# One trunk layer: gated linear attention, pooling, spatial gating, gated convolutional FFN

A Trainium2 kernel in Tile, and a series of changes to it. Each change is traced through the code, then its result is given.

The kernel first computes the attention, pooling and gating branches tile by tile, and then runs the feed-forward layer over `BLOCKS`, each made of two halves of at most `CW` columns. Float32 operands are split into a high and a low `F32R` part, and three matmuls per product add up in PSUM. Small generators held in `Pipe` heaps spread the work of the other engines between the matmuls, while tile tags with fixed `bufs` hand out SBUF and PSUM slots and tracked reads and writes produce the waits between engines. In the last part of a block `ffn2` adds each product into `x2` and `sqadd` sums the squares of the columns into an `acc` tile. `finish`, or `last_norm` for half 0 of the final block, turns these sums into 1/rms, multiplies by the `V_NF` gain and stores `x2` to `yT`.

## The inputs

The reference program's inputs, by name, type and shape:

~~~text
x_prompt: float32 [1, 256, 1024]
x_sample: float32 [1, 2048, 1024]
norm1_g: float32 [1, 1024]
w_in: float32 [1, 1024, 2336]
gla_gate_w2: float32 [1, 2, 16, 256]
gla_gate_b: float32 [1, 2, 256]
gla_norm_g: float32 [1, 512]
sgu_ln_g: float32 [1, 256]
sgu_ln_b: float32 [1, 256]
sgu_w: float32 [1, 4, 128, 128]
sgu_b: float32 [1, 4, 128]
pool_w: float32 [1, 4, 64, 64]
pool_scale: float32 [1, 256]
w_o: float32 [1, 1024, 1024]
norm2_g: float32 [1, 1024]
w_ffn_in: float32 [1, 1024, 5632]
conv_w: float32 [1, 3, 2816]
conv_b: float32 [1, 2816]
w_ffn_out: float32 [1, 2816, 1024]
norm_f: float32 [1024]
~~~

## The kernel

This version passes the check below. Parts that the changes do not touch are left out, as marked.

~~~python
import heapq
from contextlib import ExitStack
import numpy as np
import concourse.bass as bass
import concourse.tile as tile
from concourse import mybir
from concourse._compat import with_exitstack
F32 = mybir.dt.float32
F32R = mybir.dt.float32r
U8 = mybir.dt.uint8
AF = mybir.ActivationFunctionType
ALU = mybir.AluOpType
PSUM = bass.MemoryType.PSUM
DRAM = bass.MemoryType.DRAM
P = 128
D = 1024
KD = D // P
S_SAMPLE = 2048
S_PROMPT = 256
T = S_SAMPLE + S_PROMPT
NT = T // P
DFF = 2816
NJ = DFF // P
EPS = 1e-6
W1C = 1312
W2C = 1024
NRAW = 4
NAO = 10
NSR = 3
NT1 = 6
NRG = 3
NX = 4
AB = dict(acc=2, sq=1, hh=2, rb=1)
HG = 4
FG = (8, 3, 6, 16, 5, 2)
FF = (3, 2, 4, 3, 1, 0)
# ... lines 37 to 40 left out
HP = (5, 3, 3, 3)
HL = (2, 2)
BM = (12, 9, 1, 6, 3)
MAN = ("DVE", "Activation", "Pool", "SP")
G1 = (0, 512, 896, 1312)
PARTS = (4, 3, 3, 4, 4, 4)
NU = max(PARTS)
CW = 292
C_ID = 0
C_TF = 128
C_TB = 256
C_MF = 384
C_MB = 512
C_CI = 640
C_IW = 642
C_EL = 644
C_ER = 660
C_N = 676
V_G1 = 0
V_SO = 8
V_G2 = 16
V_NF = 24
V_SB = 32
V_CW = 36
V_CB = V_CW + 3 * NJ
V_N = V_CB + NJ
CH = 288
BLOCKS = [
# ... lines 69 to 72 left out
SUPERS = [(12, 4), (8, 4), (16, 2), (4, 4), (0, 4)]
class Pipe:
    def __init__(self):
        self.pos, self.n, self.heap = 0, 0, []
    def add(self, gen, delay=0):
        self.n += 1
        heapq.heappush(self.heap, (self.pos + delay, self.n, gen))
    def step(self):
        at, n, gen = heapq.heappop(self.heap)
        try:
            d = next(gen)
        except StopIteration:
            return
        heapq.heappush(self.heap, (max(at, self.pos) + d, n, gen))
    def tick(self):
        self.pos += 1
        while self.heap and self.heap[0][0] <= self.pos:
            self.step()
    def flush(self):
        while self.heap:
            self.step()
@with_exitstack
def trunk(ctx: ExitStack, tc: tile.TileContext, xT, wa, wb, gw2, gb, rows, wsT, plw, wo, w1, w2, vec, cst, yT):
    nc = tc.nc
    V, SC, GP, TE, SY = nc.vector, nc.scalar, nc.gpsimd, nc.tensor, nc.sync
    const = ctx.enter_context(tc.tile_pool(name="const", bufs=1))
    rawp = ctx.enter_context(tc.tile_pool(name="rawp", bufs=NRAW, side="right"))
    psp = ctx.enter_context(tc.tile_pool(name="psp", bufs=1, space=PSUM))
    dr = ctx.enter_context(tc.tile_pool(name="dr", bufs=1, space=DRAM))
    ctx.enter_context(tc.manual_schedule(engines={mybir.EngineType.PE}))
    def ps(name):
        return psp.tile([P, 512], F32, tag="ps", name=name, bufs=5)
    def pmt(name):
        return psp.tile([P, 512], F32, tag="pm", name=name, bufs=3)
    def rawt(name):
        return rawp.tile([P, 1024], F32, tag="raw", name=name)
    d_q = [dr.tile([P, 512], F32, name=f"dq{i}") for i in range(NT)]
    d_o = [dr.tile([P, 512], F32, name=f"do{i}") for i in range(NT)]
    d_e = [dr.tile([P, 512], F32, name=f"de{i}") for i in range(NT)]
    d_c = [dr.tile([P, 2, 2, P], F32, name=f"dc{i}") for i in range(NT)]
    d_w = [dr.tile([P, KD, P], F32, name=f"dw{c}") for c in range(KD)]
    d_x = {s: dr.tile([P, KD, n * P], F32, name=f"dx{s}") for s, n in SUPERS}
    d_h = {s: dr.tile([P, KD, n * P], F32, name=f"dh{s}") for s, n in SUPERS[:2]}
    d_b = {(b, kk): dr.tile([P, 7, CW], F32, name=f"db{b}_{kk}") for b in range(1, len(BLOCKS)) for kk in range(4)}
    cs = const.tile([P, C_N], F32, name="cs")
    vc = const.tile([P, V_N], F32, name="vc")
    ident = cs[:, C_ID:C_ID + P]
    tri = const.tile([P, 2, P], F32R, name="tri")
    msk = const.tile([P, 2, P], U8, name="msk")
    ones = const.tile([P, P], F32, name="ones")
    V.memset(ones, 1.0)
    mhalf = const.tile([P, 8], F32, name="mhalf")
    V.memset(mhalf, -0.5)
    rr = const.tile([P, NT], F32, name="rr")
    rh = const.tile([P, NT], F32, name="rh")
    cc = const.tile([P, NT, 4], F32, name="cc")
    r2 = const.tile([P, NT], F32, name="r2")
    def split(hi, lo, src, scale=None, eng=None):
        if scale is None:
            SC.activation(hi, src, AF.Copy)
            (eng or V).tensor_tensor(out=lo, in0=src, in1=hi.bitcast(F32), op=ALU.subtract)
        else:
            SC.activation(hi, src, AF.Copy, scale=scale)
            V.scalar_tensor_tensor(out=lo, in0=src, scalar=scale, in1=hi.bitcast(F32),
                                   op0=ALU.mult, op1=ALU.subtract)
    def mm3(out, lh, ll, rhs_h, rhs_l, first, last):
        TE.matmul(out, lh, rhs_h, start=first, stop=False)
        TE.matmul(out, lh, rhs_l, start=False, stop=False)
        TE.matmul(out, ll, rhs_h, start=False, stop=last)
# ... lines 142 to 146 left out
    def pool(name, bufs, side=None):
        return tc.alloc_tile_pool(name=name, bufs=bufs, side=side, reuse_waits="tile")
    xpool = pool("xpool", 2)
    if True:
# ... lines 151 to 154 left out
        wh = [wp.tile([P, 2, W1C], F32R, name=f"wk{k}") for k in range(KD)]
        XW = 16 + P
        PAD = 8
        xs, post = {}, {}
        def load1(i):
            xt = xpool.tile([P, KD, P], F32, tag="xt", name="xt")
            SY.dma_start(out=xt, in_=xT[i])
            xs[i] = [xt]
        def prep1(i):
            xt = xs[i][0]
            xh = xpool.tile([P, KD, P], F32R, tag="xh", name="xh")
            xl = xpool.tile([P, KD, P], F32R, tag="xl", name="xl")
            split(xh, xl, xt)
            sq = sp.tile([P, KD, P], F32, tag="sq", name="sq", bufs=1)
            SC.activation(sq, xt, AF.Square)
            GP.tensor_tensor(out=sq[:, 0:4], in0=sq[:, 0:4], in1=sq[:, 4:8], op=ALU.add)
            GP.tensor_tensor(out=sq[:, 0:2], in0=sq[:, 0:2], in1=sq[:, 2:4], op=ALU.add)
            GP.tensor_tensor(out=sq[:, 0], in0=sq[:, 0], in1=sq[:, 1], op=ALU.add)
            xs[i] = (xh, xl, sq)
# ... lines 174 to 196 left out
        zw = sp.tile([98, 512], F32R, name="zw", bufs=1)
        SC.activation(zw, zr[:, 0:512], AF.Copy)
        V.tensor_tensor(out=zw[32:64], in0=zr[32:64, 0:512], in1=zw[32:64].bitcast(F32), op=ALU.subtract)
        zl = sp.tile([98, 512], F32R, tag="qd", name="zl", bufs=1)
        V.tensor_tensor(out=zl[96:98], in0=zr[96:98, 0:512], in1=zw[96:98].bitcast(F32), op=ALU.subtract)
        SY.dma_start(out=zw[97:98].bitcast(F32), in_=zl[97:98].bitcast(F32))
        pw = sp.tile([P, 2, P], F32, name="pw", bufs=1)
        SY.dma_start(out=pw, in_=plw)
        NZ = 2
        af = [sp.tile([P, 512], F32, name=f"af{i}", bufs=1) for i in range(NZ)]
        ab = [sp.tile([P, 512], F32, name=f"ab{i}", bufs=1) for i in range(NZ)]
        for t_ in af + ab:
            GP.memset(t_, 0.0)
        lrs = [sp.tile([98, P], F32R, name=f"lrs{i}", bufs=1) for i in range(NZ)]
        for t_ in lrs:
            GP.memset(t_[96:98].bitcast(F32), 1.0)
        def stat1(i):
            pss = ps("pss")
            TE.matmul(pss[:, 0:1], xs[i][2][:, 0], ones[:, 0:1], start=True, stop=True)
            ms = sp.tile([P, 1], F32, tag="ms", name="ms")
            V.tensor_scalar(out=ms, in0=pss[:, 0:1], scalar1=1.0 / D, scalar2=EPS, op0=ALU.mult, op1=ALU.add)
            GP.tensor_tensor(out=rr[:, i:i + 1], in0=ms, in1=mhalf[:, 0:1], op=ALU.pow)
            GP.tensor_scalar(out=rh[:, i:i + 1], in0=rr[:, i:i + 1], scalar1=0.5, scalar2=None, op0=ALU.mult)
        def evac1(i, p1, pm, g):
            c0, c1 = G1[g], G1[g + 1]
            SC.activation(p1[:, c0:c1], pm[g][:, 0:c1 - c0], AF.Copy, scale=rr[:, i:i + 1])
        def main1(tiles):
            p1 = {i: sp.tile([P, W1C], F32, tag="p1", name="p1", bufs=3) for i in tiles}
            pm = {i: [(ps if n else pmt)(f"pm{g}") for g in range(3)] for n, i in enumerate(tiles)}
            def mm(i, k, g):
                xh, xl, _ = xs[i]
                c0, c1 = G1[g], G1[g + 1]
                mm3(pm[i][g][:, 0:c1 - c0], xh[:, k], xl[:, k], wh[k][:, 0, c0:c1], wh[k][:, 1, c0:c1], k == 0, k == KD - 1)
                pipe.tick()
# ... lines 231 to 253 left out
        def post1(i, p1):
# ... lines 255 to 259 left out
            lr3 = sp.tile([P, 3, 32], F32, tag="lr3", name="lr3", bufs=1)
# ... lines 261 to 268 left out
            xp = sp.tile([P, 2, 2 * PAD + P], F32, tag="xp", name="xp", bufs=3)
# ... lines 270 to 273 left out
            e1 = sp.tile([P, 512], F32, tag="e1", name="e1", bufs=1)
# ... lines 275 to 277 left out
            la = sp.tile([P, 512], F32, tag="la", name="la", bufs=1)
            V.scalar_tensor_tensor(out=la, in0=pz, scalar=0.0, in1=e1, op0=ALU.min, op1=ALU.subtract)
            lah = sp.tile([P, 512], F32R, tag="lah", name="lah", bufs=1)
            lal = sp.tile([P, 512], F32R, tag="lal", name="lal", bufs=1)
# ... lines 282 to 303 left out
            qd = sp.tile([P, 512], F32, tag="qd", name="qd", bufs=1)
            kd = sp.tile([P, 512], F32, tag="kd", name="kd", bufs=1)
            SC.activation(qd, pg, AF.Exp)
            SC.activation(kd, pg, AF.Exp, scale=-1.0)
            ee = sp.tile([P, 4, 2], F32, tag="ee", name="ee")
# ... lines 309 to 322 left out
            qT = sp.tile([P, 512], F32, tag="qT", name="qT")
            kT = sp.tile([P, 512], F32, tag="kT", name="kT", bufs=1)
# ... lines 325 to 331 left out
            if not last_of:
                nx = sp.tile([P, 512], F32, tag="sx", name="sx")
# ... lines 334 to 352 left out
            at = sp.tile([P, 512], F32, tag="at", name="at", bufs=1)
# ... lines 354 to 358 left out
            os_ = sp.tile([P, 512], F32, tag="os", name="os", bufs=1)
            SC.activation(os_, po, AF.Copy)
            GP.dma_start(out=d_o[i], in_=os_)
        def pool_tile(i, xp, first, last):
            W = 2 * PAD + P
            s2 = sp.tile([P, 2, W], F32, tag="s2", name="s2", bufs=1)
            s4 = sp.tile([P, 2, W], F32, tag="s4", name="s4", bufs=1)
            s8 = sp.tile([P, W], F32, tag="s8", name="s8", bufs=1)
            s16 = sp.tile([P, W], F32, tag="s16", name="s16", bufs=1)
# ... lines 368 to 371 left out
            dd = sp.tile([P, 2, P], F32, tag="dd", name="dd", bufs=1)
# ... lines 373 to 382 left out
            co = sp.tile([P, 2, 2, P], F32R, tag="co", name="co", bufs=1)
# ... lines 384 to 414 left out
    if True:
# ... lines 416 to 419 left out
        wh = [wp.tile([P, 2, W2C], F32R, name=f"vk{k}") for k in range(KD)]
        ws = wp.tile([P, 4, P], F32, name="ws")
        rw = wp.tile([P, 512], F32, name="rw")
        xs, ld = {}, {}
        ready = pipe.pos + 34
        def hold(d):
            return max(d, ready - pipe.pos)
        def load2(i):
            xt = xpool.tile([P, KD, P], F32, tag="xt", name="xt2")
            SY.dma_start(out=xt, in_=xT[i])
            first_of, last_of = i in (0, 16), i in (15, 17)
            sl = sp2.tile([P, 512], F32, tag="sl", name="sl", bufs=3)
# ... lines 432 to 439 left out
            qT = sp2.tile([P, 512], F32, tag="qT", name="qT2")
            SY.dma_start(out=qT, in_=d_q[i])
            oi = sp2.tile([P, 512], F32, tag="oi", name="oi")
            SY.dma_start(out=oi, in_=d_o[i])
            xh = xpool.tile([P, KD, P], F32R, tag="xh", name="xh2")
            xl = xpool.tile([P, KD, P], F32R, tag="xl", name="xl2")
# ... lines 446 to 454 left out
        def gla2(i, box):
# ... lines 456 to 460 left out
            sq = sp2.tile([P, 512], F32, tag="sq", name="sq2", bufs=1)
            SC.activation(sq, oi, AF.Square)
            so = sp2.tile([P, 4], F32, tag="so", name="so")
# ... lines 464 to 470 left out
        def sgu2(i, pm, get, t0):
            uv = sp2.tile([P, 512], F32, tag="uv", name="uv")
            SC.activation(uv, pm, AF.Gelu_apprx_tanh, scale=rr[:, i:i + 1])
            bs = sp2.tile([P, 8], F32, tag="bs", name="bs")
            V.bn_stats(out=bs[:, 0:6], in_=uv[:, 256:512])
            mv = sp2.tile([P, 2], F32, tag="mv", name="mv")
# ... lines 477 to 479 left out
            vn = sp2.tile([P, 256], F32, tag="vn", name="vn")
# ... lines 481 to 498 left out
        def gate2(i, pm, box, get, t0):
            oi, so = ld[i][2], box["so"]
            th = sp2.tile([P, 512], F32, tag="th", name="th")
# ... lines 502 to 512 left out
        def pool2(i, get, t0):
            mh, ml = get()
            SY.dma_start(out=mh[:, 6:8, t0:t0 + P].bitcast(F32), in_=d_c[i][:, 0])
            SY.dma_start(out=ml[:, 6:8, t0:t0 + P].bitcast(F32), in_=d_c[i][:, 1])
            return
            yield
# ... lines 519 to 524 left out
            def mm(k, g):
                mm3(pm[g], xh[:, k], xl[:, k], wh[k][:, 0, g * 512:(g + 1) * 512], wh[k][:, 1, g * 512:(g + 1) * 512],
                    k == 0, k == KD - 1)
                hpipe.tick()
                pipe.tick()
# ... lines 530 to 541 left out
        def wo_load(c):
            raws = []
            for a in range(2):
                rv = box2["acc"].tile([P, 4, P], F32, tag="wr", name="wr", bufs=2)
                SY.dma_start(out=rv, in_=d_w[c][:, 4 * a:4 * a + 4])
                raws.append(rv)
            oh = box2["o"].tile([P, KD, P], F32R, tag="oh", name="oh")
            ol = box2["o"].tile([P, KD, P], F32R, tag="ol", name="ol")
            return raws, oh, ol
        def wo_split(w, a):
            raws, oh, ol = w
            split(oh[:, 4 * a:4 * a + 4], ol[:, 4 * a:4 * a + 4], raws[a])
        def xr_load(s, m, c):
            xr = box2["o"].tile([P, 4, P], F32, tag="xr", name="xr")
            SY.dma_start(out=xr[:, 0:m], in_=xT[s:s + m, :, c].rearrange("i p t -> p i t"))
            return xr
        def stat2(s, m, acc, alloc):
            pn = ps("pn2")
            for q in range(m):
# ... lines 561 to 570 left out
        def hmake(alloc):
            while hjobs:
# ... lines 573 to 593 left out
                hjobs.pop(0)
        def store(dst, src):
            SY.dma_start(out=dst, in_=src)
            return
            yield
        def out2(s, m, get, between=None):
# ... lines 600 to 602 left out
            alloc = atmp if between else lambda name: box2["acc"].tile([P, 256], F32, tag=name, name=name, bufs=AB[name])
# ... lines 604 to 635 left out
        def getter(s):
            def get():
                if "o" not in box2:
                    s1p.release()
                    box2["acc"] = pool("accp", 2, "right")
                    box2["o"] = pool("s2o", 2, "right")
                if s not in box2:
                    box2[s] = tuple(box2["o"].tile([P, KD, 512], F32R, tag=f"m{a}", name=f"m{a}", bufs=1) for a in "hl")
                return box2[s]
            return get
# ... lines 646 to 670 left out
    with tc.manual_schedule(engines={getattr(mybir.EngineType, n) for n in MAN}):
# ... lines 672 to 674 left out
        def tmp(name):
            return fu.tile([P, CW], F32, tag="t", name=name, bufs=NT1)
        def xtmp(name):
            return ft.tile([P, 2, CW], F32, tag="x", name=name, bufs=NX)
        def atmp(name):
            if name in ("acc", "rb"):
                return ft.tile([P, CW], F32, tag="ac", name=name, bufs=2)
            return ft.tile([P, CW], F32, tag="sq", name=name, bufs=2)
        def begin(gen):
            pipe.add(gen, next(gen))
        def cols_of(segs):
            col, out = 0, []
            for (base, S, s0, n) in segs:
                out.append((col, base, S, s0 - 1, s0 + n + 1))
                col += n + 2
            return col, out
        def load_cols(dst, segs, ks, src):
            for (col, base, S, lo, hi) in cols_of(segs)[1]:
                if lo < 0:
                    zero(dst[:, :, col:col + 1])
                if hi > S:
                    zero(dst[:, :, col + hi - 1 - lo:col + hi - lo])
                for s, m in SUPERS:
                    a, e = max(lo, s * P - base, 0), min(hi, (s + m) * P - base, S)
                    if a < e:
                        o = base - s * P
                        SY.dma_start(out=dst[:, :, col + a - lo:col + e - lo], in_=src[s][:, ks, o + a:o + e])
        def zero(ap):
            GP.memset(ap, 0.0)
        def width_of(blk):
            return max(cols_of(segs)[0] for segs in blk)
        def load_pair(blk, q, kk, src):
            w, segs = width_of(blk), blk[q]
            t = xtmp("xs")
            n = cols_of(segs)[0]
            if n < w:
                zero(t[:, :, n:w])
            load_cols(t, segs, slice(kk, kk + 5, 4), src)
            return t[:, :, 0:w]
        BP = dict(B11=(0, 0), B21=(0, 1), T3=(1, 0), B22=(1, 1), T1=(2, 0), T2=(2, 1), T4=(3, 0))
        PAIRS = ((0, V), (2, V), (1, GP), (3, GP))
        def btiles():
            return [fb.tile([P, 2, 2 if p < 3 else 1, 4, CW], F32R, tag=f"B{p}", name=f"B{p}") for p in range(4)]
        def hprep(blk, box):
            w = box["w"] = width_of(blk)
            B = box["B"] = btiles()
            xs = {0: [load_pair(blk, q, 0, d_h) for q in range(2)]}
            yield 4
            xs[1] = [load_pair(blk, q, 1, d_h) for q in range(2)]
            yield box["wait"]
            def put(n, kk, src, eng=None):
                p, e = BP[n]
                split(B[p][:, 0, e, kk, 0:w], B[p][:, 1, e, kk, 0:w], src, eng=eng)
            for kk in range(4):
                if 1 <= kk < 3:
                    xs[kk + 1] = [load_pair(blk, q, kk + 1, d_h) for q in range(2)]
                h = {(a, q): xs[kk][q][:, a] for q in range(2) for a in range(2)}
                put("B11", kk, h[0, 0])
                V.tensor_tensor(out=h[0, 0], in0=h[0, 1], in1=h[0, 0], op=ALU.subtract)
# ... lines 734 to 746 left out
        def bmake(bi):
# ... lines 748 to 750 left out
            for segs in blk:
                dg = atmp("rb")
                n, cols = cols_of(segs)
                if n < w:
                    zero(dg[:, n:w])
                for (col, base, S, lo, hi) in cols:
                    if lo < 0:
                        zero(dg[:, col:col + 1])
                    if hi > S:
                        zero(dg[:, col + hi - 1 - lo:col + hi - lo])
                    t = max(lo, 0)
                    while t < min(hi, S):
                        i, r = divmod(base + t, P)
                        e = min(t + P - r, hi, S)
                        SC.activation(dg[:, col + t - lo:col + e - lo], ident[:, r:r + e - t], AF.Copy, scale=r2[:, i:i + 1])
                        t = e
                rb.append(dg[:, 0:w])
            yield BM[0]
            pr = [ps("pr3") for _ in range(2)]
            for q in range(2):
                TE.matmul(pr[q][:, 0:w], ones, rb[q], start=True, stop=True)
            for q in range(2):
                SC.activation(rb[q], pr[q][:, 0:w], AF.Copy)
            for kk in range(4):
                x = [load_pair(blk, q, kk, d_x) for q in range(2)]
                yield BM[1]
                for q in range(2):
                    for a in range(2):
                        k = kk + 4 * a
                        V.scalar_tensor_tensor(out=x[q][:, a], in0=x[q][:, a], scalar=vc[:, V_G2 + k:V_G2 + k + 1],
                                               in1=rb[q], op0=ALU.mult, op1=ALU.mult)
                        yield 2
                yield BM[2]
# ... lines 784 to 788 left out
                yield BM[3]
                for p, t in enumerate((x[0], x[1], y, z)):
                    m = 2 if p < 3 else 1
                    SY.dma_start(out=d_b[bi, kk][:, 2 * p:2 * p + m, 0:w], in_=t[:, 0:m])
                    yield BM[4]
        def bload(bi, box):
            w = box["w"] = width_of(BLOCKS[bi])
            B = box["B"] = btiles()
            got = {}
            def load(kk, p):
                m = 2 if p < 3 else 1
                got[kk, p] = xtmp("b")[:, 0:m, 0:w]
                SY.dma_start(out=got[kk, p], in_=d_b[bi, kk][:, 2 * p:2 * p + m, 0:w])
# ... lines 802 to 804 left out
            for kk in range(4):
                for p, eng in PAIRS:
                    m = 2 if p < 3 else 1
                    hi, src = B[p][:, 0, 0:m, kk, 0:w], got.pop((kk, p))
                    SC.activation(hi, src, AF.Copy)
                    yield HL[0]
                    eng.tensor_tensor(out=B[p][:, 1, 0:m, kk, 0:w], in0=src, in1=hi.bitcast(F32), op=ALU.subtract)
                    yield HL[1]
                    if kk < 3:
# ... lines 814 to 816 left out
        def loadw1(i):
            j = i % NJ
            ra, ru = rawt("rawa").rearrange("p (k n) -> p k n", k=KD), rawt("rawu").rearrange("p (k n) -> p k n", k=KD)
            SY.dma_start(out=ra, in_=w1[j][:, 0])
            SY.dma_start(out=ru, in_=w1[j][:, 1])
            rw1[i] = ra, ru
        def comb(out, a, b, o):
            if out is None:
                out = fa.tile([P, 4, P], F32, tag="sr", name="sr", bufs=NSR)
            GP.tensor_tensor(out=out, in0=a, in1=b, op=o)
            return out
        def operands():
            total = len(BLOCKS) * NJ
            def s1_of(i):
                ru = rw1[i][1]
                return comb(None, ru[:, 0:4], ru[:, 4:8], ALU.add)
            s1 = s1_of(0)
            s2 = comb(None, s1, rw1[0][0][:, 0:4], ALU.subtract)
            for i in range(total):
                ra, ru = rw1.pop(i)
                A = fw[i] = {}
                def op(n, src, eng=None):
                    A[n] = fa.tile([P, 2, 4, P], F32R, tag="ao", name=n, bufs=NAO)
                    split(A[n][:, 0], A[n][:, 1], src, eng=eng)
                op("A11", ra[:, 0:4])
                yield
                op("S2", s2)
                s3 = comb(None, ra[:, 0:4], ru[:, 0:4], ALU.subtract)
                yield
                op("S1", s1, GP)
# ... lines 847 to 857 left out
                if i + 1 < total:
                    s2 = comb(None, s1, rw1[i + 1][0][:, 0:4], ALU.subtract)
                if i + 2 < total:
                    loadw1(i + 2)
                yield
        ops = operands()
        def astep(n=1):
            for _ in range(n):
                next(ops, None)
        def lead(n, d):
            for _ in range(n):
                astep()
                yield d
        def ffn1(i, j, box, us):
# ... lines 872 to 874 left out
            def prod(bank, a, b, start):
                for kk in range(4):
                    st = start and kk == 0
                    o, ah, al, bh, bl = bank[:, 0:w], A[a][:, 0, kk], A[a][:, 1, kk], B[BP[b][0]][:, 0, BP[b][1], kk, 0:w], B[BP[b][0]][:, 1, BP[b][1], kk, 0:w]
                    TE.matmul(o, ah, bh, start=st, stop=False, skip_group_check=True)
                    TE.matmul(o, ah, bl, start=False, stop=False, skip_group_check=True)
                    TE.matmul(o, al, bh, start=False, stop=kk == 3, skip_group_check=True)
                    if kk == 0:
                        if fast and a in ("A12", "A22"):
                            pipe.add(lead(1, 0), 12)
                        else:
                            astep()
                    pipe.tick()
                    hpipe.tick()
            def add(out, a, b):
                V.tensor_tensor(out=out, in0=a, in1=b, op=ALU.add)
            cw = lambda e: vc[:, V_CW + e * NJ + j:V_CW + e * NJ + j + 1]
            out = us[j] = {}
            def gate(q, a, up, d):
                yield d[0]
                t0 = tmp("t0")[:, 0:no]
                SC.activation(t0, a[:, 1:1 + no], AF.Identity, scale=cw(1), bias=vc[:, V_CB + j:V_CB + j + 1])
                yield d[1]
                V.scalar_tensor_tensor(out=t0, in0=a[:, 0:no], scalar=cw(0), in1=t0, op0=ALU.mult, op1=ALU.add)
                V.scalar_tensor_tensor(out=t0, in0=a[:, 2:2 + no], scalar=cw(2), in1=t0, op0=ALU.mult, op1=ALU.add)
                yield d[2]
                SC.activation(t0, t0, AF.Silu)
                yield d[3]
                V.tensor_tensor(out=t0, in0=t0, in1=up[:, 1:1 + no], op=ALU.mult)
                yield d[4]
                uh = fu.tile([P, CW - 2], F32R, tag="uh", name="uh", bufs=2 * NU + 2)
                ul = fu.tile([P, CW - 2], F32R, tag="ul", name="ul", bufs=2 * NU + 2)
                SC.activation(uh[:, 0:no], t0, AF.Copy)
                yield d[5]
                V.tensor_tensor(out=ul[:, 0:no], in0=t0, in1=uh[:, 0:no].bitcast(F32), op=ALU.subtract)
                out[q] = uh, ul
            pA, pB, pC, pD = ps("fA")[:, 0:w], ps("fB")[:, 0:w], pmt("fC")[:, 0:w], ps("fD")[:, 0:w]
            prod(pA, "A11", "B11", True)
            e1 = tmp("e1")[:, 0:w]
            SC.activation(e1, pA, AF.Copy)
            prod(pB, "S2", "T2", True)
            e6 = tmp("e6")[:, 0:w]
            add(e6, pB, e1)
            prod(pC, "S1", "T1", True)
            add(e1, pC, e6)
            prod(pD, "S3", "T3", True)
            u3 = tmp("u3")[:, 0:w]
            add(u3, pD, e1)
            prod(pB, "S4", "B22", True)
            add(e1, pB, e1)
            begin(gate(1, e1, u3, GF1 if fast else GD1))
            prod(pA, "A12", "B21", False)
            begin(gate(0, pA, e6, GF0 if fast else GD0))
            prod(pD, "A22", "T4", False)
            add(e6, pD, e6)
        gr, gw = {}, {}
        def loadw2(job):
            j0, n, c, t = job
            gr[job] = fu.tile([P, NU, P], F32, tag="rg", name="rg", bufs=NRG)[:, 0:n]
            SY.dma_start(out=gr[job], in_=w2[c][:, j0:j0 + n])
        def prepw2(job):
            rv, n = gr.pop(job), job[1]
            gh = fu.tile([P, NU, P], F32R, tag="gh", name="gh", bufs=2)
            gl = fu.tile([P, NU, P], F32R, tag="gl", name="gl", bufs=2)
            gw[job] = gh, gl
            SC.activation(gh[:, 0:n], rv, AF.Copy)
            yield 2
            V.tensor_tensor(out=gl[:, 0:n], in0=rv, in1=gh[:, 0:n].bitcast(F32), op=ALU.subtract)
        def before(jobs):
            yield 1
            loadw2(jobs[0])
            loadw2(jobs[1])
            yield 12
            begin(prepw2(jobs[0]))
            yield 5
            begin(prepw2(jobs[1]))
            yield 2
            loadw2(jobs[2])
            loadw2(jobs[3])
        def sqadd(acc, src, no):
            if acc[1]:
                s = atmp("sq")[:, 0:no]
                SC.activation(s, src, AF.Square)
                yield 2
                GP.tensor_tensor(out=acc[0], in0=acc[0], in1=s, op=ALU.add)
            else:
                SC.activation(acc[0], src, AF.Square)
                acc[1] = True
        def ffn2(jobs, t, sel, xs, us, no, accs=None):
            j0, n, c, _ = jobs[t]
            gh, gl = gw.pop(jobs[t])
            at = 0
            for q in sel:
                x2 = xs[q]
                py = (ps if q else pmt)("py")
                for k in range(n):
                    uh, ul = us[j0 + k][q]
                    mm3(py[:, 0:no], gh[:, k], gl[:, k], uh[:, 0:no], ul[:, 0:no], k == 0, k == n - 1)
                    if at == 0 and 1 <= t and t + 1 < len(jobs):
                        begin(prepw2(jobs[t + 1]))
                    if at == 2 and 1 <= t and t + 3 < len(jobs):
                        loadw2(jobs[t + 3])
                    at += 1
                    pipe.tick()
                    bpipe.tick()
                V.tensor_tensor(out=x2[:, c, 1:1 + no], in0=py[:, 0:no], in1=x2[:, c, 1:1 + no], op=ALU.add)
                if accs and (len(sel) > 1 or q or c < KD - 1):
                    pipe.add(sqadd(accs[q], x2[:, c, 1:1 + no], no), 3 if len(sel) > 1 else 1)
        def load2f(segs, q, w):
            x2 = fu.tile([P, KD, CW], F32, tag=f"x2{q}", name="x2")
            n = cols_of(segs)[0]
            if n < w:
                zero(x2[:, :, n:w])
            load_cols(x2, segs, slice(0, KD), d_x)
            return x2
        def finish(blk, q, xs, no, acc, gaps, nxt=None):
            x2 = xs[q]
            yield gaps[0]
            starts = starts_of(no)
            pn = ps("pn")
            nb = len(starts)
            for b, c0 in enumerate(starts):
                TE.matmul(pn[:, b:b + 1], acc[:, c0:c0 + P], ones[:, 0:1], start=True, stop=True)
            yield gaps[1]
            r = ft.tile([P, 4], F32, tag="rt", name="rt", bufs=2)
            V.tensor_scalar(out=r[:, 0:nb], in0=pn[:, 0:nb], scalar1=1.0 / D, scalar2=EPS, op0=ALU.mult, op1=ALU.add)
            GP.tensor_tensor(out=r[:, 0:nb], in0=r[:, 0:nb], in1=mhalf[:, 0:nb], op=ALU.pow)
            yield gaps[2]
            dg = acc
            for b, c0 in enumerate(starts):
                n = min(P, no - b * P)
                SC.activation(dg[:, b * P:b * P + n], ident[:, P - n:P], AF.Copy, scale=r[:, b:b + 1])
            yield gaps[3]
            pr = ps("pr")
            TE.matmul(pr[:, 0:no], ones, dg[:, 0:no], start=True, stop=True)
            SC.activation(acc, pr[:, 0:no], AF.Copy)
            pr = acc
            for k in range(KD):
                yield gaps[4]
                V.scalar_tensor_tensor(out=x2[:, k, 1:1 + no], in0=x2[:, k, 1:1 + no], scalar=vc[:, V_NF + k:V_NF + k + 1],
                                       in1=pr[:, 0:no], op0=ALU.mult, op1=ALU.mult)
                if k % 4 == 3:
                    yield gaps[5]
                    for (col, base, S, lo, hi) in cols_of(blk[q])[1]:
                        SY.dma_start(out=yT[:, k - 3:k + 1, base + lo + 1:base + hi - 1], in_=x2[:, k - 3:k + 1, col + 1:col + hi - lo - 1])
            if nxt is not None:
                yield 8
                nxt()
        def starts_of(no):
            return list(range(0, no - P + 1, P)) + [no - P]
        def last_norm(blk, q, xs, no, acc):
            x2 = xs[q]
            col = lambda k: x2[:, k, 1:1 + no]
            g = lambda k: vc[:, V_NF + k:V_NF + k + 1]
            sq, dg = atmp("sq")[:, 0:no], atmp("acc")[:, 0:no]
            pn, pr = ps("pn"), ps("pr")[:, 0:no]
            starts = starts_of(no)
            nb, k = len(starts), KD - 1
            for j in range(k):
                SC.activation(col(j), col(j), AF.Copy, scale=g(j))
            SC.activation(sq, col(k), AF.Square)
            for b, c0 in enumerate(starts):
                TE.matmul(pn[:, b:b + 1], acc[:, c0:c0 + P], ones[:, 0:1], start=True, stop=False)
                TE.matmul(pn[:, b:b + 1], sq[:, c0:c0 + P], ones[:, 0:1], start=False, stop=True)
            SC.activation(col(k), col(k), AF.Copy, scale=g(k))
            r = ft.tile([P, 4], F32, tag="rt", name="rt", bufs=2)
            V.tensor_scalar(out=r[:, 0:nb], in0=pn[:, 0:nb], scalar1=1.0 / D, scalar2=EPS, op0=ALU.mult, op1=ALU.add)
            GP.tensor_tensor(out=r[:, 0:nb], in0=r[:, 0:nb], in1=mhalf[:, 0:nb], op=ALU.pow)
            for b, c0 in enumerate(starts):
                n = min(P, no - b * P)
                o, i, sc = dg[:, b * P:b * P + n], ident[:, P - n:P], r[:, b:b + 1]
                if b % 2:
                    SC.activation(o, i, AF.Copy, scale=sc)
                else:
                    V.tensor_scalar(out=o, in0=i, scalar1=sc, scalar2=None, op0=ALU.mult)
            TE.matmul(pr, ones, dg, start=True, stop=True)
            SC.activation(sq, pr, AF.Copy)
            for ks, eng, src, dma in (((0, 1, 2), V, pr, SY), ((6, 7), GP, sq, SC), ((3, 4, 5), V, pr, SY)):
                for k in ks:
                    eng.tensor_tensor(out=col(k), in0=col(k), in1=src, op=ALU.mult)
                for (c, base, S, lo, hi) in cols_of(blk[q])[1]:
                    dma.dma_start(out=yT[:, ks[0]:ks[-1] + 1, base + lo + 1:base + hi - 1], in_=x2[:, ks[0]:ks[-1] + 1, c + 1:c + hi - lo - 1])
        starts = [sum(PARTS[:q]) for q in range(len(PARTS))]
        box = {"wait": 8}
        loadw1(0)
        loadw1(1)
        pipe.add(hprep(BLOCKS[0], box), 1)
        pipe.add(lead(NAO - 1, 5), 8)
        hpipe.flush()
        bpipe = Pipe()
        out2(*due, between=pipe)
        box2["o"].release()
        box2["acc"].release()
        fu = pool("fu", 1)
        xs = {q: load2f(segs, q, box["w"]) for q, segs in enumerate(BLOCKS[0])}
        for bi, blk in enumerate(BLOCKS):
            final = bi == len(BLOCKS) - 1
            us = {}
            todo = list(range(NJ))
            no = box["w"] - 2
            nbox = {"wait": 34}
            for q, n in enumerate(PARTS):
                j0 = starts[q]
                lastq = q == len(PARTS) - 1
                sels = [(c, (0, 1)) for c in range(KD)]
                if lastq and final:
                    sels = [(c, (0, 1)) for c in range(2)] + [(c, (e,)) for e in (1, 0) for c in range(2, KD)]
                jobs = [(j0, n, c, t) for t, (c, _) in enumerate(sels)]
                while todo and todo[0] < min(j0 + n + 1, NJ):
                    j = todo.pop(0)
                    if j == NJ - 1 and not final:
                        pipe.add(bload(bi + 1, nbox))
                    if j == min(j0 + n, NJ - 1):
                        pipe.add(before(jobs))
                    ffn1(bi * NJ + j, j, box, us)
                if q == 1 and not final:
                    bpipe.add(bmake(bi + 1))
                accs = [[atmp("acc")[:, 0:no], False] for _ in range(2)] if lastq else None
                if lastq:
                    bpipe.flush()
                for t, (c, sel) in enumerate(sels):
                    ffn2(jobs, t, sel if t or not lastq else (1, 0), xs, us, no, accs)
                    if lastq and final and c == KD - 1 and sel == (1,):
                        pipe.add(finish(blk, 1, xs, no, accs[1][0], FF))
            if final:
                pipe.flush()
                last_norm(blk, 0, xs, no, accs[0][0])
            else:
                nx = {}
                for q in range(2):
                    def nxt(q=q, nx=nx, segs=BLOCKS[bi + 1][q], w=nbox["w"]):
                        nx[q] = load2f(segs, q, w)
                    pipe.add(finish(blk, q, xs, no, accs[q][0], FG, nxt), 2 + 32 * q)
                xs, box = nx, nbox
        for p_ in (fu, fa, ft, fb):
            p_.release()
def _consts():
    c = np.zeros((P, C_N), np.float32)
    t = np.arange(P)
    c[:, C_ID:C_ID + P] = np.eye(P)
    s, i = t[:, None], t[None, :]
    c[:, C_TF:C_TF + P] = (1.0 * ((i >= 64) & (s >= 64) & (s <= i)) - 1.0 * ((i < 64) & (s > i) & (s < 64))) / 16.0
    c[:, C_TB:C_TB + P] = (1.0 * ((i < 64) & (s >= i) & (s < 64)) - 1.0 * ((i >= 64) & (s >= 64) & (s < i))) / 16.0
    c[:, C_MF:C_MF + P] = s <= i
    c[:, C_MB:C_MB + P] = s >= i
    c[:, C_CI:C_CI + 2] = (t[:, None] // 64 == np.arange(2)[None]) / 16.0
    win = np.array([[2, 8], [4, 16]])
    for half in range(2):
# ... lines 1123 to 1133 left out
def kernel(**inputs):
# ... lines 1135 to 1159 left out
    w2 = np.ascontiguousarray(g["w_ffn_out"][0].reshape(NJ, P, KD, P).transpose(2, 1, 0, 3))
    so = np.concatenate([g["gla_norm_g"][0], np.ones(256, f), g["pool_scale"][0]])
    cols = [g["norm1_g"][0].reshape(KD, P).T, so.reshape(KD, P).T, g["norm2_g"][0].reshape(KD, P).T,
            g["norm_f"].reshape(KD, P).T, g["sgu_b"][0].T]
    cols += [g["conv_w"][0, e].reshape(NJ, P).T for e in range(3)] + [g["conv_b"][0].reshape(NJ, P).T]
    vec = np.ascontiguousarray(np.concatenate(cols, 1))
    arrays = dict(xT=xT, wa=wa, wb=wb, gw2=gw2, gb=gb, rows=rows, wsT=wsT, plw=plw, wo=wo, w1=w1, w2=w2, vec=vec,
                  cst=_consts())
    nc = _bacc.Bacc("TRN2", target_bir_lowering=False, num_devices=1)
    args = [nc.dram_tensor(f"in_{n}", a.shape, mybir.dt.from_np(a.dtype), kind="ExternalInput").ap() for n, a in arrays.items()]
    y = nc.dram_tensor("out_y", (P, KD, T), F32, kind="ExternalOutput").ap()
# ... lines 1171 to 1178 left out
~~~

## The check

Each version is built for the chip and then run in the instruction-level simulator with its race detector on. The run must end, and the outputs must be finite and agree with the reference within bounds. A version can fail by a data race (a PSUM bank conflict among them), a semaphore race, a deadlock, NaN or inf, wrong values, a read of memory that it has not written, or a refusal by the build. The simulator fills memory that was never written with NaN and refuses most reads of bytes that still belong to an earlier tile. Tile gives a tile its slot at its first write; tiles of one tag take their slots in the order in which the code first writes them, while other ready work may be reordered; a deadlock over slots is found when the kernel is built.

## Change 1, to the kernel above

~~~diff
--- before.py
+++ after.py
@@ -951,16 +951,18 @@
             yield 2
             loadw2(jobs[2])
             loadw2(jobs[3])
-        def sqadd(acc, src, no):
+        def sqadd(acc, src, no, g=None):
             if acc[1]:
                 s = atmp("sq")[:, 0:no]
                 SC.activation(s, src, AF.Square)
                 yield 2
-                GP.tensor_tensor(out=acc[0], in0=acc[0], in1=s, op=ALU.add)
+                (GP if g is None else V).tensor_tensor(out=acc[0], in0=acc[0], in1=s, op=ALU.add)
             else:
                 SC.activation(acc[0], src, AF.Square)
                 acc[1] = True
-        def ffn2(jobs, t, sel, xs, us, no, accs=None):
+            if g is not None:
+                SC.activation(src, src, AF.Copy, scale=g)
+        def ffn2(jobs, t, sel, xs, us, no, accs=None, scaled=False):
             j0, n, c, _ = jobs[t]
             gh, gl = gw.pop(jobs[t])
             at = 0
@@ -978,8 +980,9 @@
                     pipe.tick()
                     bpipe.tick()
                 V.tensor_tensor(out=x2[:, c, 1:1 + no], in0=py[:, 0:no], in1=x2[:, c, 1:1 + no], op=ALU.add)
-                if accs and (len(sel) > 1 or q or c < KD - 1):
-                    pipe.add(sqadd(accs[q], x2[:, c, 1:1 + no], no), 3 if len(sel) > 1 else 1)
+                if accs and not (scaled and q == 0 and c == KD - 1):
+                    g = vc[:, V_NF + c:V_NF + c + 1] if scaled and q == 0 else None
+                    pipe.add(sqadd(accs[q], x2[:, c, 1:1 + no], no, g), 3 if len(sel) > 1 else 1)
         def load2f(segs, q, w):
             x2 = fu.tile([P, KD, CW], F32, tag=f"x2{q}", name="x2")
             n = cols_of(segs)[0]
@@ -1049,7 +1052,7 @@
                     V.tensor_scalar(out=o, in0=i, scalar1=sc, scalar2=None, op0=ALU.mult)
             TE.matmul(pr, ones, dg, start=True, stop=True)
             SC.activation(sq, pr, AF.Copy)
-            for ks, eng, src, dma in (((0, 1, 2), V, pr, SY), ((6, 7), GP, sq, SC), ((3, 4, 5), V, pr, SY)):
+            for ks, eng, src, dma in (((0, 1), V, pr, SY), ((2, 3), V, pr, SY), ((6, 7), GP, sq, SC), ((4, 5), V, pr, SY)):
                 for k in ks:
                     eng.tensor_tensor(out=col(k), in0=col(k), in1=src, op=ALU.mult)
                 for (c, base, S, lo, hi) in cols_of(blk[q])[1]:
@@ -1093,7 +1096,7 @@
                 if lastq:
                     bpipe.flush()
                 for t, (c, sel) in enumerate(sels):
-                    ffn2(jobs, t, sel if t or not lastq else (1, 0), xs, us, no, accs)
+                    ffn2(jobs, t, sel if t or not lastq else (1, 0), xs, us, no, accs, final)
                     if lastq and final and c == KD - 1 and sel == (1,):
                         pipe.add(finish(blk, 1, xs, no, accs[1][0], FF))
             if final:
~~~

The change lets `sqadd` take a gain that scales half 0's columns of the final block in place, moves those accumulations to the vector engine, and splits the output of `last_norm` into four groups. Two things are to be checked: whether each column of `x2` for half 0 is multiplied by its `V_NF` gain exactly once, and whether the four `ks` groups store every column once after its multiply.

In the last part of the final block `ffn2` receives `accs` and `final` as `scaled`, so for `q == 0` and `c` from 0 to 6 it builds `g = vc[:, V_NF + c:V_NF + c + 1]`. Each such `sqadd` squares `src` and then runs `SC.activation(src, src, AF.Copy, scale=g)`, which writes the scaled column back into `x2`. `pipe.flush()` finishes all seven before `last_norm` begins. `last_norm` still holds `for j in range(k):` with `k` equal to 7, and `SC.activation(col(j), col(j), AF.Copy, scale=g(j))` multiplies columns 0 to 6 a second time. Column 7 is excluded by `scaled and q == 0 and c == KD - 1`, so it takes only `scale=g(k)`. Columns 0 to 6 carry their gain squared, and column 7 carries it once.

The groups are (0, 1), (2, 3), (6, 7) and (4, 5), which name eight columns once each, and every store of `ks[0]:ks[-1] + 1` follows its two multiplies. The squares were taken before either scaling, so `r` is right. The stores therefore deliver seven columns of half 0 wrong by one extra factor of their gain.

Verdict: it gives wrong values.

Result: the version gave wrong values.

~~~text
output 0 (1, 256, 1024): relative error 3.515e-06 (under 2e-2 is asked for); farthest at (0, 30, 667): 10.414002418518066 for 10.414159774780273
output 1 (1, 2048, 1024): relative error 2.496e+00 (under 2e-2 is asked for); farthest at (0, 262, 86): 323.93255615234375 for 37.4140739440918
~~~

## Change 2, to the kernel above

~~~diff
--- before.py
+++ after.py
@@ -951,16 +951,18 @@
             yield 2
             loadw2(jobs[2])
             loadw2(jobs[3])
-        def sqadd(acc, src, no):
+        def sqadd(acc, src, no, g=None):
             if acc[1]:
                 s = atmp("sq")[:, 0:no]
                 SC.activation(s, src, AF.Square)
                 yield 2
-                GP.tensor_tensor(out=acc[0], in0=acc[0], in1=s, op=ALU.add)
+                (GP if g is None else V).tensor_tensor(out=acc[0], in0=acc[0], in1=s, op=ALU.add)
             else:
                 SC.activation(acc[0], src, AF.Square)
                 acc[1] = True
-        def ffn2(jobs, t, sel, xs, us, no, accs=None):
+            if g is not None:
+                SC.activation(src, src, AF.Copy, scale=g)
+        def ffn2(jobs, t, sel, xs, us, no, accs=None, scaled=False):
             j0, n, c, _ = jobs[t]
             gh, gl = gw.pop(jobs[t])
             at = 0
@@ -978,8 +980,9 @@
                     pipe.tick()
                     bpipe.tick()
                 V.tensor_tensor(out=x2[:, c, 1:1 + no], in0=py[:, 0:no], in1=x2[:, c, 1:1 + no], op=ALU.add)
-                if accs and (len(sel) > 1 or q or c < KD - 1):
-                    pipe.add(sqadd(accs[q], x2[:, c, 1:1 + no], no), 3 if len(sel) > 1 else 1)
+                if accs and not (scaled and q == 0 and c == KD - 1):
+                    g = vc[:, V_NF + c:V_NF + c + 1] if scaled and q == 0 else None
+                    pipe.add(sqadd(accs[q], x2[:, c, 1:1 + no], no, g), 3 if len(sel) > 1 else 1)
         def load2f(segs, q, w):
             x2 = fu.tile([P, KD, CW], F32, tag=f"x2{q}", name="x2")
             n = cols_of(segs)[0]
@@ -1025,20 +1028,19 @@
         def last_norm(blk, q, xs, no, acc):
             x2 = xs[q]
             col = lambda k: x2[:, k, 1:1 + no]
-            g = lambda k: vc[:, V_NF + k:V_NF + k + 1]
             sq, dg = atmp("sq")[:, 0:no], atmp("acc")[:, 0:no]
-            pn, pr = ps("pn"), ps("pr")[:, 0:no]
+            pn, pm, pr = ps("pn"), ps("pm"), ps("pr")[:, 0:no]
             starts = starts_of(no)
             nb, k = len(starts), KD - 1
-            for j in range(k):
-                SC.activation(col(j), col(j), AF.Copy, scale=g(j))
             SC.activation(sq, col(k), AF.Square)
             for b, c0 in enumerate(starts):
-                TE.matmul(pn[:, b:b + 1], acc[:, c0:c0 + P], ones[:, 0:1], start=True, stop=False)
-                TE.matmul(pn[:, b:b + 1], sq[:, c0:c0 + P], ones[:, 0:1], start=False, stop=True)
-            SC.activation(col(k), col(k), AF.Copy, scale=g(k))
+                TE.matmul(pn[:, b:b + 1], acc[:, c0:c0 + P], ones[:, 0:1], start=True, stop=True)
             r = ft.tile([P, 4], F32, tag="rt", name="rt", bufs=2)
             V.tensor_scalar(out=r[:, 0:nb], in0=pn[:, 0:nb], scalar1=1.0 / D, scalar2=EPS, op0=ALU.mult, op1=ALU.add)
+            for b, c0 in enumerate(starts):
+                TE.matmul(pm[:, b:b + 1], sq[:, c0:c0 + P], ones[:, 0:1], start=True, stop=True)
+            SC.activation(col(k), col(k), AF.Copy, scale=vc[:, V_NF + k:V_NF + k + 1])
+            V.scalar_tensor_tensor(out=r[:, 0:nb], in0=pm[:, 0:nb], scalar=1.0 / D, in1=r[:, 0:nb], op0=ALU.mult, op1=ALU.add)
             GP.tensor_tensor(out=r[:, 0:nb], in0=r[:, 0:nb], in1=mhalf[:, 0:nb], op=ALU.pow)
             for b, c0 in enumerate(starts):
                 n = min(P, no - b * P)
@@ -1049,7 +1051,7 @@
                     V.tensor_scalar(out=o, in0=i, scalar1=sc, scalar2=None, op0=ALU.mult)
             TE.matmul(pr, ones, dg, start=True, stop=True)
             SC.activation(sq, pr, AF.Copy)
-            for ks, eng, src, dma in (((0, 1, 2), V, pr, SY), ((6, 7), GP, sq, SC), ((3, 4, 5), V, pr, SY)):
+            for ks, eng, src, dma in (((0, 1), V, pr, SY), ((2, 3), V, pr, SY), ((6, 7), GP, sq, SC), ((4, 5), V, pr, SY)):
                 for k in ks:
                     eng.tensor_tensor(out=col(k), in0=col(k), in1=src, op=ALU.mult)
                 for (c, base, S, lo, hi) in cols_of(blk[q])[1]:
@@ -1093,7 +1095,7 @@
                 if lastq:
                     bpipe.flush()
                 for t, (c, sel) in enumerate(sels):
-                    ffn2(jobs, t, sel if t or not lastq else (1, 0), xs, us, no, accs)
+                    ffn2(jobs, t, sel if t or not lastq else (1, 0), xs, us, no, accs, final)
                     if lastq and final and c == KD - 1 and sel == (1,):
                         pipe.add(finish(blk, 1, xs, no, accs[1][0], FF))
             if final:
~~~

The change moves half 0's gain scaling into `sqadd`, sums the last column's squares in a separate tile `pm`, and splits the output into four groups. Two things are to be checked: whether `r` combines `pn` and `pm` with each column's unscaled squares and `EPS` counted once, and whether `pn`, `pm` and `pr` all obtain slots of tag `ps` without a circular wait.

For half 0 of the final block `sqadd` handles columns 0 to 6. The first call squares into `acc[0]`, six more add `s`, and each call scales `src` only in its last line, a tracked write after the read by `AF.Square`. Column 7 is excluded by `c == KD - 1`, and `last_norm` squares it into `sq` before it scales `col(k)`. `V.tensor_scalar` makes `r` from `pn` times 1/1024 plus `EPS`, and `V.scalar_tensor_tensor` adds `pm` times 1/1024 to it. Eight unscaled squares and one `EPS` reach the `pow`, and each column receives one gain.

Tag `ps` has `bufs=5`, and `pn`, `pm` and `pr` are first written in that order, so they need at most three slots. The `py`, `pn` and `pr` of half 1 have their readers in `ffn2` and `finish`, all issued before `last_norm` by `pipe.flush()`, and those readers use nothing that `last_norm` makes. Inside it `pr` needs `dg`, `dg` needs `r`, and `r` needs `pn` and `pm`. The chain runs one way, so every slot request is met.

Verdict: it passes the check.

Result: the version passed the check.

## Change 3, on top of change 2

~~~diff
--- before.py
+++ after.py
@@ -1029,7 +1029,7 @@
             x2 = xs[q]
             col = lambda k: x2[:, k, 1:1 + no]
             sq, dg = atmp("sq")[:, 0:no], atmp("acc")[:, 0:no]
-            pn, pm, pr = ps("pn"), ps("pm"), ps("pr")[:, 0:no]
+            pn, pr = ps("pn"), ps("pr")[:, 0:no]
             starts = starts_of(no)
             nb, k = len(starts), KD - 1
             SC.activation(sq, col(k), AF.Square)
@@ -1038,9 +1038,9 @@
             r = ft.tile([P, 4], F32, tag="rt", name="rt", bufs=2)
             V.tensor_scalar(out=r[:, 0:nb], in0=pn[:, 0:nb], scalar1=1.0 / D, scalar2=EPS, op0=ALU.mult, op1=ALU.add)
             for b, c0 in enumerate(starts):
-                TE.matmul(pm[:, b:b + 1], sq[:, c0:c0 + P], ones[:, 0:1], start=True, stop=True)
+                TE.matmul(pn[:, 4 + b:5 + b], sq[:, c0:c0 + P], ones[:, 0:1], start=True, stop=True)
             SC.activation(col(k), col(k), AF.Copy, scale=vc[:, V_NF + k:V_NF + k + 1])
-            V.scalar_tensor_tensor(out=r[:, 0:nb], in0=pm[:, 0:nb], scalar=1.0 / D, in1=r[:, 0:nb], op0=ALU.mult, op1=ALU.add)
+            V.scalar_tensor_tensor(out=r[:, 0:nb], in0=pn[:, 4:4 + nb], scalar=1.0 / D, in1=r[:, 0:nb], op0=ALU.mult, op1=ALU.add)
             GP.tensor_tensor(out=r[:, 0:nb], in0=r[:, 0:nb], in1=mhalf[:, 0:nb], op=ALU.pow)
             for b, c0 in enumerate(starts):
                 n = min(P, no - b * P)
~~~

The change drops the tile `pm` and writes the last column's sums of squares into columns 4 onward of `pn`. Two things are to be checked: whether matmuls with `start=True` on `pn[:, 4 + b:5 + b]` leave correct every sum that `r` takes from the bank, and whether tensor-engine writes and vector-engine reads of that one bank are ordered against each other.

Every tile slice `[:, 0:w]` lies within `CW` = 292 columns, so `no` is at most 290 and `starts_of(no)` gives at most three entries. The `acc` sums take columns 0 to 2 of `pn` and the `sq` sums take columns 4 to 6, which are disjoint. Each matmul has `start=True, stop=True` and contracts all 128 partitions, so one instruction completes one sum. The Trainium skill's PSUM page states that a starting matmul clears the bank's written-bits and leaves its data. A finished sum needs no bit, since each later matmul into `pn` also starts its own group on another column. All of these sums stand.

`V.tensor_scalar` reads `pn[:, 0:nb]` between the two groups of matmuls. Accesses of two engines to one tensor within one bank are serialised by the framework, so the `sq` matmuls wait for that read, and `V.scalar_tensor_tensor` waits for those matmuls. Of the matmuls into `pn` the first read waits for the `acc` group alone, so the order is matmul, read, matmul, read. The waits follow the order of the code and close no circle.

Verdict: it passes the check.

Result: the version passed the check.

## Change 4, to the kernel above

~~~diff
--- before.py
+++ after.py
@@ -1049,7 +1049,7 @@
                     V.tensor_scalar(out=o, in0=i, scalar1=sc, scalar2=None, op0=ALU.mult)
             TE.matmul(pr, ones, dg, start=True, stop=True)
             SC.activation(sq, pr, AF.Copy)
-            for ks, eng, src, dma in (((0, 1, 2), V, pr, SY), ((6, 7), GP, sq, SC), ((3, 4, 5), V, pr, SY)):
+            for ks, eng, src, dma in (((0, 1), V, pr, SY), ((2, 3), V, pr, SY), ((6, 7), GP, sq, SC), ((4, 5), V, pr, SY)):
                 for k in ks:
                     eng.tensor_tensor(out=col(k), in0=col(k), in1=src, op=ALU.mult)
                 for (c, base, S, lo, hi) in cols_of(blk[q])[1]:
~~~

The change regroups the final multiplies and stores of `last_norm` from three column groups into four, with columns 0 to 5 handled in pairs. Two things are to be checked: whether the groups together multiply and store each of the eight columns exactly once, and whether each store to `yT` waits for both multiplies of its slice of `x2`.

The four groups are (0, 1), (2, 3), (6, 7) and (4, 5). The inner loop `for k in ks:` multiplies `col(k)` once per entry, so eight multiplies cover columns 0 to 7. The store slices `ks[0]:ks[-1] + 1` are 0:2, 2:4, 6:8 and 4:6, which are disjoint and together cover 0:8. Each column is multiplied once and stored once.

Every store reads `x2[:, ks[0]:ks[-1] + 1, c + 1:c + hi - lo - 1]`. A segment ends at column `c + hi - lo - 1`, which is at most `1 + no`, so the slice lies inside what the two multiplies of `col(k)` wrote. Both are issued before the store and overlap its bytes, so the transfer waits for both completions, whether it is issued on `SY` or on `SC`. Groups (0, 1), (2, 3) and (4, 5) run on the vector engine with `pr`. Group (6, 7) runs on GpSimd with `sq`, the SBUF copy, because the Trainium skill's PSUM page gives GpSimd no access to PSUM. A later multiply touches other columns than an earlier store reads, so no multiply waits for a store.

Verdict: it passes the check.

Result: the version passed the check.

## Change 5, on top of change 3

~~~diff
--- before.py
+++ after.py
@@ -956,7 +956,7 @@
                 s = atmp("sq")[:, 0:no]
                 SC.activation(s, src, AF.Square)
                 yield 2
-                (GP if g is None else V).tensor_tensor(out=acc[0], in0=acc[0], in1=s, op=ALU.add)
+                GP.tensor_tensor(out=acc[0], in0=acc[0], in1=s, op=ALU.add)
             else:
                 SC.activation(acc[0], src, AF.Square)
                 acc[1] = True
@@ -1033,14 +1033,12 @@
             starts = starts_of(no)
             nb, k = len(starts), KD - 1
             SC.activation(sq, col(k), AF.Square)
-            for b, c0 in enumerate(starts):
-                TE.matmul(pn[:, b:b + 1], acc[:, c0:c0 + P], ones[:, 0:1], start=True, stop=True)
+            for s in (acc, sq):
+                for b, c0 in enumerate(starts):
+                    TE.matmul(pn[:, b:b + 1], s[:, c0:c0 + P], ones[:, 0:1], start=s is acc, stop=s is sq, skip_group_check=True)
+            SC.activation(col(k), col(k), AF.Copy, scale=vc[:, V_NF + k:V_NF + k + 1])
             r = ft.tile([P, 4], F32, tag="rt", name="rt", bufs=2)
             V.tensor_scalar(out=r[:, 0:nb], in0=pn[:, 0:nb], scalar1=1.0 / D, scalar2=EPS, op0=ALU.mult, op1=ALU.add)
-            for b, c0 in enumerate(starts):
-                TE.matmul(pn[:, 4 + b:5 + b], sq[:, c0:c0 + P], ones[:, 0:1], start=True, stop=True)
-            SC.activation(col(k), col(k), AF.Copy, scale=vc[:, V_NF + k:V_NF + k + 1])
-            V.scalar_tensor_tensor(out=r[:, 0:nb], in0=pn[:, 4:4 + nb], scalar=1.0 / D, in1=r[:, 0:nb], op0=ALU.mult, op1=ALU.add)
             GP.tensor_tensor(out=r[:, 0:nb], in0=r[:, 0:nb], in1=mhalf[:, 0:nb], op=ALU.pow)
             for b, c0 in enumerate(starts):
                 n = min(P, no - b * P)
~~~

The change puts the `sqadd` additions on GpSimd and accumulates the matmuls over `acc` and then `sq` into the same columns of `pn`, read once into `r`. Two things are to be checked: whether every column `b` of `pn` still accumulates onto its `acc` sum when the `sq` matmul arrives, and whether `col(k)` is scaled only after `sq` has taken its square.

The loop now runs all `b` for `acc` first, with `start=s is acc`, and then all `b` for `sq` without a start. With `no` at least `P`, as the slices `c0:c0 + P` need, `starts_of(no)` holds 0 and `no - P`, so there are at least two columns. The stationary operand `acc[:, c0:c0 + P]` has 128 columns, so each matmul writes all four quadrants. The Trainium skill's PSUM page states that a starting matmul clears the written-bits of the whole 2 KiB bank over the quadrants it writes. The start on column 1 therefore clears the bit of column 0, and a third start clears that of column 1. Only the last column keeps its bit. When the `sq` matmuls arrive, every earlier column has a clear bit and is overwritten. The matmuls carry `skip_group_check=True`, and nothing refuses them.

`SC.activation(sq, col(k), AF.Square)` stands before the scaling of `col(k)`, and the tracked write after read keeps that order, so this place holds. For all but the last column of `pn`, `r` is formed from the squares of column 7 alone, and the tokens of those columns leave with too large a 1/rms.

Verdict: it gives wrong values.

Result: the version gave wrong values.

~~~text
output 0 (1, 256, 1024): relative error 3.515e-06 (under 2e-2 is asked for); farthest at (0, 30, 667): 10.414002418518066 for 10.414159774780273
output 1 (1, 2048, 1024): relative error 6.451e-01 (under 2e-2 is asked for); farthest at (0, 143, 347): 112.43379211425781 for 37.75127410888672
~~~
